# A change to a kernel

A Trainium2 kernel in Tile. Each change is traced through the code before it is run; then its result is given, and at the end why.

## The inputs

From the reference program:

~~~python
D_MODEL = 1024
BATCH = 1
SEQ = 256
DEPTH = 1
HEAD_DIM = 64
NSA_HEADS = 8
NSA_KV_GROUPS = 2
NSA_REP = NSA_HEADS // NSA_KV_GROUPS
CMP_BLOCK = 32
CMP_STRIDE = 16
CMP_HIDDEN = 128
SLC_BLOCK = 64
SLC_TOP = 16
NSA_WINDOW = 512
NSA_QBLOCK = 64
FORCE_SCORE = 1.0e4
DIL_CONFIGS = ((128, 1), (512, 4), (2048, 16))
DIL_GROUPS = 3
DIL_HEADS_PER_GROUP = 4
DIL_HEADS = DIL_GROUPS * DIL_HEADS_PER_GROUP
DIL_QBLOCK = 128
D_FF = 2816
CONV_WIDTH = 3
RMS_EPS = 1e-6
NEG_INF = -1e30
D_IN = (NSA_HEADS * HEAD_DIM + 6 * NSA_KV_GROUPS * HEAD_DIM + 3 * NSA_HEADS
        + 3 * DIL_HEADS * HEAD_DIM + 2 * D_MODEL)
kernel_name = "hybrid_nsa_dilated_gated_merge"
_drawn_inputs = setup_inputs
def setup_inputs(seed: int = 0) -> dict:
    key = jax.random.key(seed)
    ks = jax.random.split(key, 20)
    f = jnp.float32
    dh = HEAD_DIM
    def nrm(k, shape, scale):
        return jax.random.normal(k, shape, f) * scale
    return {
        "x": jax.random.normal(ks[0], (BATCH, SEQ, D_MODEL), f),
        "g_mix": 1.0 + nrm(ks[1], (DEPTH, D_MODEL), 0.01),
        "w_in": nrm(ks[2], (DEPTH, D_MODEL, D_IN), D_MODEL ** -0.5),
        "pe_cmp_k": nrm(ks[3], (DEPTH, CMP_BLOCK, dh), 0.1),
        "w_cmp_k1": nrm(ks[4], (DEPTH, CMP_BLOCK * dh, CMP_HIDDEN), (CMP_BLOCK * dh) ** -0.5),
        "w_cmp_k2": nrm(ks[5], (DEPTH, CMP_HIDDEN, dh), CMP_HIDDEN ** -0.5),
        "pe_cmp_v": nrm(ks[6], (DEPTH, CMP_BLOCK, dh), 0.1),
        "w_cmp_v1": nrm(ks[7], (DEPTH, CMP_BLOCK * dh, CMP_HIDDEN), (CMP_BLOCK * dh) ** -0.5),
        "w_cmp_v2": nrm(ks[8], (DEPTH, CMP_HIDDEN, dh), CMP_HIDDEN ** -0.5),
        "w_proj_nsa": nrm(ks[9], (DEPTH, NSA_HEADS * dh, D_MODEL), (NSA_HEADS * dh) ** -0.5),
        "w_proj_dil": nrm(ks[10], (DEPTH, DIL_HEADS_PER_GROUP * dh, D_MODEL), (DIL_HEADS_PER_GROUP * dh) ** -0.5),
        "w_out": nrm(ks[11], (DEPTH, D_MODEL, D_MODEL), D_MODEL ** -0.5),
        "g_ffn": 1.0 + nrm(ks[12], (DEPTH, D_MODEL), 0.01),
        "w_up": nrm(ks[13], (DEPTH, D_MODEL, 2 * D_FF), D_MODEL ** -0.5),
        "conv_w": nrm(ks[14], (DEPTH, CONV_WIDTH, D_FF), CONV_WIDTH ** -0.5),
        "conv_b": nrm(ks[15], (DEPTH, D_FF), 0.01),
        "w_down": nrm(ks[16], (DEPTH, D_FF, D_MODEL), D_FF ** -0.5),
        "g_final": 1.0 + nrm(ks[17], (D_MODEL,), 0.01),
    }
def setup_inputs(seed=0):
    import zlib
    import numpy as np
    out = dict(_drawn_inputs(seed))
    spreads = {}
    factors = {'g_mix': 8.0,
     'pe_cmp_k': 8.0,
     'pe_cmp_v': 9.743,
     'g_ffn': 30.866,
     'conv_b': 41.613,
     'g_final': 33.064}
    for name, (base, spread) in spreads.items():
        noise = np.random.default_rng([zlib.crc32(name.encode()), seed]).standard_normal(out[name].shape)
        drawn = base * np.exp(spread * noise) if base else spread * noise
        out[name] = __import__('jax').numpy.asarray(drawn.astype(out[name].dtype))
    for name, factor in factors.items():
        out[name] = (out[name] * factor).astype(out[name].dtype)
    return out
~~~

## The kernel

This version passes the check below. Parts that the changes do not touch are left out, as marked.

~~~python
from contextlib import ExitStack
import numpy as np
import concourse.bass as bass
import concourse.bacc as bacc
import concourse.masks as masks
import concourse.tile as tile
from concourse import mybir
from concourse.bass_utils import run_bass_kernel_spmd
F32 = mybir.dt.float32
F32R = mybir.dt.float32r
I32 = mybir.dt.int32
AF = mybir.ActivationFunctionType
OP = mybir.AluOpType
PSUM = bass.MemoryType.PSUM
S = 256
# ... lines 16 to 26 left out
SLOPE_B = [float(s) for s in (2.0 ** (-8.0 * np.arange(1, 13) / 12)).astype(np.float32)]
DIL = [((0, 0), (2, 0)), ((1, 0), (0, 1)), ((2, 1), (1, 1)), ((0, 2), (2, 2)), ((1, 2), (0, 3)), ((2, 3), (1, 3))]
INS = ["x", "g_mix", "w_in", "pe_cmp_k", "w_cmp_k1", "w_cmp_k2", "pe_cmp_v", "w_cmp_v1", "w_cmp_v2",
       "w_proj_nsa", "w_proj_dil", "w_out", "g_ffn", "w_up", "conv_w", "conv_b", "w_down", "g_final"]
def blocks(w):
# ... lines 32 to 39 left out
    for c in (1304, 2072):
        cols = [(c + (4 * g + s) * 64, c + (4 * g + s) * 64 + 64) for pair in DIL for g, s in pair]
# ... lines 42 to 46 left out
    for j in range(NF + LAG):
        if j < NF:
            b += [kc(wu, (c, c + 256)) for c in (j * 256, DFF + j * 256)]
        if j >= LAG:
            b.append(kc(wd[(j - LAG) * 256:(j - LAG + 1) * 256], (0, D)))
    return [m.reshape(128, -1) for m in b]
def small(w):
    def t(v):
        return v.reshape(-1, 128).T
    return np.concatenate([t(w["g_mix"]), t(w["g_ffn"]), t(w["conv_b"]), t(w["conv_w"]), t(w["pe_cmp_k"]),
                           t(w["pe_cmp_v"]), w["w_cmp_k2"][0], w["w_cmp_v2"][0]], axis=1)
class Unit:
    def __init__(self, n, mm, evac=None, split=None, pre=None):
        self.n, self.mm, self.evac, self.split, self.pre = n, mm, evac, split, pre
        self.raw = self.hi = self.lo = None
def build(ctx, tc, a, out):
    nc = tc.nc
    V, A, P, T = nc.vector, nc.scalar, nc.gpsimd, nc.tensor
    const = ctx.enter_context(tc.tile_pool(name="const", bufs=1))
    wraw = ctx.enter_context(tc.tile_pool(name="wraw", bufs=3))
    wsp = ctx.enter_context(tc.tile_pool(name="wsp", bufs=3))
    ps = ctx.enter_context(tc.tile_pool(name="ps", bufs=2, space=PSUM))
    ctx.enter_context(tc.manual_schedule())
    def pd(shape, tag="d"):
        return ps.tile([128] + shape, F32, name="ps_" + tag, tag=tag, bufs=1 if tag == "s" else 2)
    xT = const.tile([128, 8, S], F32, name="xT")
    sm_ = const.tile([128, 264], F32, name="small")
    ident = const.tile([128, 128], F32, name="ident")
    masks.make_identity(nc, ident)
# ... lines 76 to 84 left out
    def split_hi(u, c0=0, c1=None):
        c1 = c1 or u.n
        A.activation(u.hi[:, c0:c1], u.raw[:, c0:c1], AF.Copy)
# ... lines 88 to 110 left out
    def parts(groups, w_stationary=True, start=True, stop=True):
        banks = set()
        for (bank, po, ks) in groups:
            for (wh, wl, xh, xl) in ks:
                for x in (xh, xl):
                    l, r = (wh, x) if w_stationary else (x, wh)
                    T.matmul(po, l, r, start=start and bank not in banks, stop=False, skip_group_check=True)
                    banks.add(bank)
        for (bank, po, ks) in groups:
            for n, (wh, wl, xh, xl) in enumerate(ks):
                l, r = (wl, xh) if w_stationary else (xh, wl)
                T.matmul(po, l, r, start=False, stop=stop and n == len(ks) - 1, skip_group_check=True)
# ... lines 123 to 126 left out
    hTh = const.tile([128, 8, S], F32R, name="hTh")
    hTl = const.tile([128, 8, S], F32R, name="hTl")
# ... lines 129 to 132 left out
    def split_x(kt, g):
        A.activation(hTh[:, kt], xT[:, kt], AF.Copy, scale=g[:, kt:kt + 1])
        V.scalar_tensor_tensor(hTl[:, kt], xT[:, kt], g[:, kt:kt + 1], hTh.bitcast(F32)[:, kt],
                               op0=OP.mult, op1=OP.subtract)
    def mean_sq(acc, tag):
        p = pd([2], tag)
        for t in range(2):
            T.matmul(p[:, t:t + 1], acc[:, t * 128:(t + 1) * 128], inv_d, start=True, stop=True)
        return p
    def rstd_of(p, name):
        rs = const.tile([128, 2], F32, name=name)
        A.activation(rs, p, AF.Identity, bias=epsc)
        P.tensor_tensor(out=rs, in0=rs, in1=nhalf, op=OP.pow)
        return rs
    def rows_of(rs, name, tag):
        p = pd([S], tag)
        for t in range(2):
            T.matmul(p[:, t * 128:(t + 1) * 128], rs[:, t:t + 1].to_broadcast([128, 128]), ident,
                     start=True, stop=True)
        R = const.tile([128, S], F32, name=name)
        A.activation(R, p, AF.Copy)
# ... lines 154 to 156 left out
    st = ExitStack()
    att = st.enter_context(tc.tile_pool(name="att", bufs=1))
    qa = att.tile([128, 4, S], F32, name="qa")
    Vn = att.tile([128, 2, 280], F32, name="Vn")
    qb = att.tile([128, 6, S], F32, name="qb")
    kb = att.tile([128, 6, S], F32, name="kb")
    vb = att.tile([128, 2, 3, 256], F32, name="vb")
    QS = att.tile([128, 8, S], F32R, name="QS")
    KH = att.tile([128, 2, 2, S], F32R, name="KH")
    KL = att.tile([128, 2, S], F32R, name="KL")
    XC = att.tile([128, 4, 520], F32R, name="XC", tag="MB")
    gates = att.tile([128, 2, 24], F32, name="gates")
    oah = att.tile([128, 4, S], F32R, name="oah")
    oal = att.tile([128, 4, S], F32R, name="oal")
    obh = att.tile([128, 2, S], F32R, name="obh")
    obl = att.tile([128, 2, S], F32R, name="obl")
    rt = {}
    def mmT(u, tiles, k, xh, xl, tag="d"):
        p = pd([len(tiles), S], tag)
        wh, wl = w3(u, k)
        parts([(0, p[:, i], [(wh[:, kt, c * 128:c * 128 + 128], wl[:, kt, c * 128:c * 128 + 128], xh[:, kt], xl[:, kt])
                             for kt in range(k)]) for i, c in enumerate(tiles)])
# ... lines 179 to 181 left out
    def mm_chunks(chunks, hooks=()):
        def f(u):
            hk = dict(hooks)
            u.p = pd([2, S])
            wh, wl = w3(u, 8)
            k0 = 0
            for n in chunks:
                for q, (l, r) in enumerate(((wh, hTh), (wl, hTh), (wh, hTl))):
                    for i in range(2):
                        for kt in range(k0, k0 + n):
                            T.matmul(u.p[:, i], l[:, kt, i * 128:i * 128 + 128], r[:, kt],
                                     start=kt == 0 and i == 0 and q == 0, stop=kt == 7 and q == 2,
                                     skip_group_check=True)
# ... lines 195 to 198 left out
    def mm_nat(u, n):
        wh, wl = w3(u, 8)
        if 2 * n <= 512:
            p = pd([2, n])
            u.p = [p[:, 0], p[:, 1]]
        else:
            p = pd([2, 512], "s")
# ... lines 206 to 210 left out
    def ev_cmp(u):
        R = rt["R"]
        t = att.tile([128, 2, 2, 128], F32, name="E", tag="E", bufs=2)
        f = att.tile([128, 4, 256], F32, name="PT", tag="PT", bufs=2)
        for i in range(2):
            p = u.p[:, i].rearrange("p (s two) -> p two s", two=2)
            Rv = R.rearrange("p (s two) -> p two s", two=2)
            for g in range(2):
                for par in range(2):
                    V.tensor_tensor(out=t[par * 64:par * 64 + 64, i, g, :], in0=p[g * 64:g * 64 + 64, par],
                                    in1=Rv[g * 64:g * 64 + 64, par], op=OP.mult)
            for hf in range(2):
                P.tensor_tensor(out=f[:, 2 * i + hf].rearrange("p (c m) -> p c m", m=8),
                                in0=t[:, i].rearrange("p g (c m) -> p (g c) m", m=8),
                                in1=peT[:, None, i * 16 + hf * 8:i * 16 + hf * 8 + 8].to_broadcast([128, 32, 8]),
                                op=OP.add)
        xr["f"] = f
    def split_cmp(i):
        f = xr["f"][:, 2 * i:2 * i + 2]
        hi, lo = XC[:, 2 * i:2 * i + 2, 0:256], XC[:, 2 * i:2 * i + 2, 256:512]
        A.activation(hi, f, AF.Copy)
        P.tensor_sub(lo, f, XC.bitcast(F32)[:, 2 * i:2 * i + 2, 0:256])
    def mm_first(u):
        split_tiles(units[2])
        split_range(units[2], 0, 1120)
        ps_ = [pd([2, S]) for _ in range(2)]
        k0 = 0
        for n in CHUNKS:
            for v in range(2):
# ... lines 240 to 242 left out
                for q, (l, r) in enumerate(((wh, hTh), (wl, hTh), (wh, hTl))):
                    for i in range(2):
                        for kt in range(k0, k0 + n):
                            T.matmul(u.p[:, i], l[:, kt, i * 128:i * 128 + 128], r[:, kt],
                                     start=kt == 0 and i == 0 and q == 0, stop=kt == 7 and q == 2,
                                     skip_group_check=True)
# ... lines 249 to 252 left out
    units.append(Unit(2048, mm_first, ev_cmp))
    def ev_k(dst, lo, n=2, scale=None):
        def f(u):
            if scale is None:
                V.tensor_tensor(out=dst[:, lo:lo + n], in0=u.p, in1=bc(rt["R"], n), op=OP.mult)
            else:
                V.scalar_tensor_tensor(dst[:, lo:lo + n], u.p, scale, bc(rt["R"], n), op0=OP.mult, op1=OP.mult)
# ... lines 260 to 263 left out
    def ev_ka(u):
        k = att.tile([128, 2, S], F32, name="E", tag="E", bufs=2)
        V.tensor_tensor(out=k, in0=u.p, in1=bc(rt["R"], 2), op=OP.mult)
        for g in range(2):
            h = slice(g * 64, g * 64 + 64)
            o = slice(64 - g * 64, 128 - g * 64)
            A.activation(KH[h, g], k[h], AF.Copy)
            V.tensor_sub(KL[h], k[h], KH.bitcast(F32)[h, g])
            A.activation(KH[o, g], k[h], AF.Copy)
    units.append(Unit(2048, lambda u: None, ev_ka))
# ... lines 274 to 277 left out
    def w1_hi(u):
        for i in range(2):
            d, _, r = w1_parts(u, i)
            A.activation(d[:, :, 0], r, AF.Copy)
# ... lines 282 to 285 left out
    def mm_w1(i):
        def f(u):
            if i == 0:
                rt["ph"] = pd([2, 2, 128])
            p = rt["ph"]
            for m in range(16):
# ... lines 292 to 294 left out
                T.matmul(p[0:64, i].rearrange("p h c -> p (h c)"), x, w[:, m % 8], start=m == 0, stop=m == 15,
                         skip_group_check=True)
        return f
    def ev_v(u):
        for t in range(2):
            A.activation(Vn[:, t, :], u.p[t], AF.Copy, scale=rt["rs"][:, t:t + 1])
    def gates_of():
        A.activation(gates, Vn[:, :, 256:280], AF.Exp, scale=-1.0)
        V.tensor_scalar(gates, gates, 1.0, None, op0=OP.add)
        V.reciprocal(gates, gates)
    units.append(Unit(2240, lambda u: mm_nat(u, 280), ev_v))
    def q_parts(i):
        for g in range(2):
            h = slice(g * 64, g * 64 + 64)
            o = slice(64 - g * 64, 128 - g * 64)
            q = slice(g * 4 + 2 * i, g * 4 + 2 * i + 2)
            A.activation(QS[h, q], qa[h, 2 * i:2 * i + 2], AF.Copy)
            V.tensor_sub(QS[o, q], qa[h, 2 * i:2 * i + 2], QS.bitcast(F32)[h, q])
    units.append(Unit(2048, mm_plain, ev_k(qa, 0, scale=-0.125)))
    units.append(Unit(2048, mm_w1(0), split=(w1_hi, w1_lo)))
    units.append(Unit(2048, mm_plain, ev_k(qa, 2, scale=-0.125)))
    units.append(Unit(2048, mm_w1(1), split=(w1_hi, w1_lo)))
    for i in range(3):
        units.append(Unit(2048, mm_plain, ev_k(qb, 2 * i, scale=-0.125)))
    for i in range(3):
        units.append(Unit(2048, mm_plain, ev_k(kb, 2 * i)))
    def ev_vb(i):
        def f(u):
            for t in range(2):
                A.activation(vb[:, t, i, :], u.p[t], AF.Copy, scale=rt["rs"][:, t:t + 1])
        return f
    for i in range(3):
        units.append(Unit(2048, lambda u: mm_nat(u, 256), ev_vb(i)))
    ML = {}
    def ev_ml(i):
        def f(u):
            ab = i // 4
            if i % 4 == 0:
                ML[ab] = att.tile([128, 8, S], F32, name="ML%d" % ab, tag="MA" if ab == 0 else "MB")
            ev_k(ML[ab], 2 * (i % 4))(u)
        return f
    for i in range(8):
        units.append(Unit(2048, mm_plain, ev_ml(i)))
    mixh, mixl = [], []
    def mix_out(i, h):
        if h == 0:
            mixh.append(att.tile([128, 4, S], F32R, name="mixh", tag="E", bufs=2))
            mixl.append(att.tile([128, 4, S], F32R, name="mixl", tag="PT", bufs=2))
        hs = slice(4 * i + 2 * h, 4 * i + 2 * h + 2)
        ho = slice(2 * h, 2 * h + 2)
        m = ML[0][:, hs]
        V.tensor_tensor(out=m, in0=m, in1=ML[1][:, hs], op=OP.add)
        A.activation(mixh[i][:, ho], m, AF.Copy)
        V.tensor_sub(mixl[i][:, ho], m, mixh[i].bitcast(F32)[:, ho])
    def mm_pd(u):
        for h in range(4):
            p = mmT(u, [2 * h, 2 * h + 1], 2, obh, obl, "do"[h % 2])
            mB = ML[1][:, 2 * h:2 * h + 2]
            V.tensor_tensor(out=mB, in0=p, in1=mB, op=OP.mult)
            if h % 2:
                mix_out(0, h // 2)
    def mm_pn(i):
        def f(u):
            for h in range(2):
                p = mmT(u, [2 * h, 2 * h + 1], 4, oah, oal)
                m = ML[0][:, 4 * i + 2 * h:4 * i + 2 * h + 2]
                V.tensor_tensor(out=m, in0=p, in1=m, op=OP.mult)
# ... lines 362 to 364 left out
    units.append(Unit(2048, mm_pn(0)))
    units.append(Unit(2048, mm_pd))
    units.append(Unit(2048, mm_pn(1)))
    def mm_out(u):
        u.p = pd([2, S], "o")
        wh, wl = w3(u, 8)
        for k in range(4):
            for q, (l, r) in enumerate(((wh, mixh), (wl, mixh), (wh, mixl))):
                for i in range(2):
                    for kt in (2 * k, 2 * k + 1):
                        T.matmul(u.p[:, i], l[:, kt, i * 128:i * 128 + 128], r[kt // 4][:, kt % 4],
                                 start=kt == 0 and i == 0 and q == 0, stop=k == 3 and q == 2, skip_group_check=True)
    def ev_out(c):
        def f(u):
            x = xT[:, 2 * c:2 * c + 2]
            V.tensor_tensor(out=x, in0=x, in1=u.p, op=OP.add)
            for k in range(2):
                split_x(2 * c + k, G2)
            if c == 0:
                rt["sqs"] = att.tile([128, 4, 2, S], F32, name="sqs", tag="MA")
            sq = rt["sqs"][:, c]
            P.tensor_tensor(out=sq, in0=x, in1=x, op=OP.mult)
            if c:
                P.tensor_tensor(out=sq, in0=sq, in1=rt["sq"], op=OP.add)
            rt["sq"] = sq
            if c == 3:
                rt["acc2"] = const.tile([128, S], F32, name="acc2")
                P.tensor_tensor(out=rt["acc2"], in0=sq[:, 0], in1=sq[:, 1], op=OP.add)
        return f
    for c in range(4):
        units.append(Unit(2048, mm_out, ev_out(c)))
    ffn = {}
    def ev_u(j):
        def f(u):
            f_ = ffn["pool"]
            U = f_.tile([128, 2, S + 2], F32, name="U", tag="U", bufs=2)
            V.memset(U[:, :, 0:2], 0.0)
            V.tensor_tensor(out=U[:, :, 2:], in0=u.p, in1=bc(rt["R2"], 2), op=OP.mult)
            C = f_.tile([128, 2, S], F32, name="C", tag="C", bufs=2)
            for c in range(2):
                t = 2 * j + c
                A.activation(C[:, c], U[:, c, 2:], AF.Identity, scale=CW(2, t), bias=CB[:, t:t + 1])
            for w in (1, 0):
                for c in range(2):
                    t = 2 * j + c
                    V.scalar_tensor_tensor(C[:, c], U[:, c, w:w + S], CW(w, t), C[:, c], op0=OP.mult, op1=OP.add)
            ffn["C", j] = C
        return f
    def pre_g(j):
        def f(u):
            C = ffn["C", j]
            A.activation(C, C, AF.Gelu_apprx_tanh)
            V.tensor_tensor(out=C, in0=C, in1=bc(rt["R2"], 2), op=OP.mult)
        return f
    def ev_g(j):
        def f(u):
            f_ = ffn["pool"]
            M = f_.tile([128, 2, S], F32, name="M", tag="M", bufs=2)
            V.tensor_tensor(out=M, in0=u.p, in1=ffn["C", j], op=OP.mult)
            ffn["M", j] = M
        return f
    def post_g(j):
        def f():
            f_ = ffn["pool"]
            M = ffn["M", j]
            h = f_.tile([128, 2, S], F32R, name="ah", tag="ah", bufs=4)
            l = f_.tile([128, 2, S], F32R, name="al", tag="al", bufs=4)
            A.activation(h, M, AF.Copy)
# ... lines 433 to 442 left out
    def mm_down(j):
        def f(u):
            if j == 0:
                s2 = pd([2, 512], "s")
                ta = pd([512], "t")
                tb = pd([512], "t")
# ... lines 449 to 465 left out
    for j in range(NF + LAG):
        if j < NF:
            units.append(Unit(2048, mm_up(j, 0), ev_u(j)))
            units.append(Unit(2048, mm_up(j, 1), ev_g(j), pre=pre_g(j)))
        if j >= LAG:
            units.append(downs[j - LAG])
# ... lines 472 to 475 left out
    tabs = {}
# ... lines 477 to 483 left out
    def tables_pool2():
# ... lines 485 to 489 left out
        bi = att.tile([128, 257], I32, name="bi", tag="TB", bufs=2)
        P.iota(bi[:, 0:256], pattern=[[-1, 256]], base=256, channel_multiplier=1)
        P.iota(bi[:, 256:257], pattern=[[0, 1]], base=0, channel_multiplier=1)
        for j in range(4):
            for g in range(2):
                P.tensor_scalar(TC[:, :, j, g, :], cb, SLOPE_A[g * 4 + j], None, op0=OP.mult)
# ... lines 496 to 499 left out
        TA = att.tile([128, 8, 256], F32, name="TA", tag="MA")
        tabs.update(TC=TC, TA=TA, cb=cb, bi=bi)
    def tables_dve():
        M01 = att.tile([128, 2, 16], F32, name="M01")
        V.tensor_scalar(M01, tabs["cb"], 0.0, None, op0=OP.is_ge)
        pi = att.tile([128, 512], I32, name="pi", tag="TB", bufs=2)
        bi = tabs["bi"]
        for i, r in enumerate((4, 16)):
            V.tensor_scalar(pi[:, i * 256:i * 256 + 256], bi[:, 0:256], r - 1, None, op0=OP.bitwise_and)
        V.tensor_scalar(pen[:, 2:4].rearrange("p a b -> p (a b)"), pi, 0.0, BIG, op0=OP.is_gt, op1=OP.mult)
# ... lines 510 to 514 left out
        tabs.update(M01=M01, mg=mg)
# ... lines 516 to 518 left out
    def table(out, slope, kind):
        V.scalar_tensor_tensor(out, base, slope, pen[:, kind], op0=OP.mult, op1=OP.add)
    def nsa_tables(j):
        for h in (j, j + 4):
            table(tabs["TA"][:, h], SLOPE_A[h], 0)
    cmp_ = {}
    def cmp_sum():
        S2 = att.tile([64, 2, 128], F32, name="S2", tag="c1")
        p = rt["ph"][0:64]
        A.activation(S2, p[:, :, 0], AF.Copy)
        V.tensor_tensor(out=S2, in0=p[:, :, 1], in1=S2, op=OP.add)
        cmp_["S2"] = S2
    def cmp_fold():
        cmp_["cm"] = pd([512], "o")
        p = cmp_["cm"][:, 0:64].rearrange("p (i c) -> p i c", i=2)
        for i in range(2):
            T.matmul(p[:, i], cmp_["S2"][:, i], tabs["E2"], start=True, stop=True)
    def cmp_gelu():
        w = att.tile([128, 3, 64], F32, name="gl")
        x, y, e = w[:, 0], w[:, 1], w[:, 2]
        A.activation(x, cmp_["cm"][:, 0:64], AF.Copy)
        V.tensor_tensor(out=y, in0=x, in1=x, op=OP.mult)
        V.tensor_scalar(y, y, 0.044715, 1.0, op0=OP.mult, op1=OP.add)
        V.tensor_tensor(out=y, in0=y, in1=x, op=OP.mult)
        V.tensor_scalar(y, y, -50.0, None, op0=OP.max)
        A.activation(e, y, AF.Exp, scale=-2.0 * float(np.sqrt(2.0 / np.pi)))
        V.tensor_scalar(e, e, 1.0, None, op0=OP.add)
        V.reciprocal(e, e)
        hk = att.tile([128, 32], F32, name="hk")
        hv = att.tile([128, 4, 32], F32, name="hv")
        V.tensor_tensor(out=hk, in0=x[:, 0:32], in1=e[:, 0:32], op=OP.mult)
        V.tensor_tensor(out=hv, in0=x[:, None, 32:64].to_broadcast([128, 4, 32]),
                        in1=e[:, None, 32:64].to_broadcast([128, 4, 32]), op=OP.mult)
        cmp_["hk"], cmp_["hv"] = hk, hv
    def cmp_kv():
        p = cmp_["cm"][:, 64:224]
        for g in range(2):
            T.matmul(p[g * 64:g * 64 + 64, 0:32], w2[:, 0, :], cmp_["hk"], start=True, stop=True)
        T.matmul(p[:, 64:128], cmp_["hv"].rearrange("p r c -> p (r c)"), w2[:, 1, :], start=True, stop=True)
        cmp_["pkv"] = p
    def cmp_kv_ev():
        p = cmp_["pkv"]
        kc = cmp_["kc"]
        for g in range(2):
            V.tensor_copy(kc[g * 64:g * 64 + 64, g * 16:g * 16 + 16], p[g * 64:g * 64 + 64, g * 16:g * 16 + 16])
        vc = att.tile([128, 2, 64], F32, name="vc")
        for g in range(2):
            V.tensor_scalar(vc[:, g, :], p[:, 64:128], tabs["mg"][:, g:g + 1], None, op0=OP.mult)
        cmp_["vc"] = vc
    class Cmp:
        def qk(self):
            p = cmp_["cm"][:, 256:512].rearrange("p (t j c) -> p t j c", t=2, j=4)
            for t in range(2):
                for j in range(4):
                    T.matmul(p[:, t, j], qa[:, j, t * 128:(t + 1) * 128], cmp_["kc"], start=True, stop=True)
            self.p = p
        def sm(self):
            E = att.tile([128, 2, 8, 16], F32, name="Ec", tag="c1")
            st_ = att.tile([128, 3, 2, 8], F32, name="cst")
            mn, dn, f = st_[:, 0], st_[:, 1], st_[:, 2]
            V.tensor_tensor(out=E, in0=self.p.rearrange("p t j (g c) -> p t (j g) c", g=2),
                            in1=tabs["TC"].rearrange("p t j g c -> p t (j g) c"), op=OP.add)
            V.tensor_reduce(out=mn, in_=E, op=OP.min, axis=mybir.AxisListType.X)
            V.tensor_tensor(out=E, in0=E, in1=mn[:, :, :, None].to_broadcast([128, 2, 8, 16]), op=OP.subtract)
            A.activation(E, E, AF.Exp, scale=-1.0)
            self.E, self.dn, self.f = E, dn, f
        def sm2(self):
            E, dn, f = self.E, self.dn, self.f
            for t in range(2):
                V.tensor_tensor(out=E[:, t], in0=E[:, t], in1=tabs["M01"][:, t, None, :].to_broadcast([128, 8, 16]),
                                op=OP.mult)
            V.tensor_reduce(out=dn, in_=E, op=OP.add, axis=mybir.AxisListType.X)
            V.tensor_scalar(dn, dn, 1e-30, None, op0=OP.max)
            V.reciprocal(dn, dn)
            for t in range(2):
                V.tensor_tensor(out=f[:, t].rearrange("p (j g) -> p j g", g=2),
                                in0=dn[:, t].rearrange("p (j g) -> p j g", g=2),
                                in1=gates[:, t].rearrange("p (g j b) -> p j g b", g=2, j=4)[:, :, :, 0], op=OP.mult)
            V.tensor_tensor(out=E, in0=E, in1=f[:, :, :, None].to_broadcast([128, 2, 8, 16]), op=OP.mult)
        def tr(self):
            p = pd([S], "t")
            for t in range(2):
                T.transpose(p[:, t * 128:(t + 1) * 128], self.E[:, t].rearrange("p h c -> p (h c)"), ident)
            self.pt = p
        def te(self):
            pT = att.tile([128, S], F32, name="pcT")
            V.tensor_copy(pT, self.pt)
            cmp_["pT"] = pT
        def pv(self):
            pass
        def fin(self):
# ... lines 610 to 755 stand in the diff
    loaded = 3
    u0, u1 = units[0], units[1]
    def load_to(n):
        nonlocal loaded
        while loaded < min(n, len(units)):
            load_unit(units[loaded])
            loaded += 1
    for u in (u0, u1):
        u.raw = wraw.tile([128, UW], F32, name="raw", tag="raw")
        split_tiles(u)
    wm = att.tile([128, 512], F32, name="PT", tag="PT", bufs=2)
    V.memset(wm, 0.0)
    nc.scalar.dma_start(sm_, a["small"])
    pre = att.tile([128, 1], F32, name="pre")
    A.activation(pre, wm[:, 0:1], AF.Exp)
    pw = pd([512], "t")
    for n in (512, 512):
        T.matmul(pw[:, :n], wm[:, :128], wm[:, :n], start=True, stop=True)
    k0 = 0
    for n in CHUNKS:
        nc.sync.dma_start(xT[:, k0:k0 + n], a["xT"][:, k0:k0 + n])
        for u in (u0, u1):
            load_range(u, k0 * 256, (k0 + n) * 256)
        k0 += n
    kc0 = att.tile([128, 32], F32, name="kc0")
    V.memset(kc0, 0.0)
    cmp_["kc"] = kc0
    for i in range(4):
        V.memset(XC.bitcast(F32)[:, i, 512:520], 0.0)
    E2 = att.tile([64, 32], F32, name="E2")
    V.tensor_tensor(out=E2, in0=ident[0:64, 0:32], in1=ident[0:64, 32:64], op=OP.add)
    tabs["E2"] = E2
    tables_pool1()
    units[2].raw = wraw.tile([128, UW], F32, name="raw", tag="raw")
    for c in (0, 1120):
        load_range(units[2], c, c + 1120)
    sq1 = att.tile([128, 8, S], F32, name="sq1", tag="MA")
    k0 = 0
    for n in CHUNKS:
        for kt in range(k0, k0 + n):
            split_x(kt, G1)
        for u in (u0, u1):
            split_range(u, k0 * 256, (k0 + n) * 256)
        k0 += n
    for c in range(4):
        q = sq1[:, 2 * c:2 * c + 2]
        P.tensor_tensor(out=q, in0=xT[:, 2 * c:2 * c + 2], in1=xT[:, 2 * c:2 * c + 2], op=OP.mult)
        if c:
            P.tensor_tensor(out=q, in0=q, in1=sq1[:, 2 * c - 2:2 * c], op=OP.add)
# ... lines 805 to 813 stand in the diff
    for i, u in enumerate(units):
        load_to(i + LA)
        for it in at(i - 3):
            it.fin()
        for it in at(i - 2):
            it.te()
        for it in at(i - 1):
            it.sm()
        if i == 8:
            cmp_gelu()
        if i != 1:
            lo_of(i + 1)
        for it in at(i - 1):
            it.sm2()
        if i == 4:
            q_parts(0)
        if i == 5:
            gates_of()
        if i == 7:
# ... lines 833 to 840 stand in the diff
        if i == NFIRST:
            st.close()
            ffn["pool"] = ctx.enter_context(tc.tile_pool(name="ffn", bufs=1))
            gf = ffn["pool"].tile([128, D], F32, name="gf")
            nc.scalar.dma_start(gf, bass.AP(tensor=a["g_final"].tensor, offset=a["g_final"].offset,
                                            ap=[[0, 128], [1, D]]))
            X = ffn["pool"].tile([128, 2, D], F32, name="X")
            sq = ffn["pool"].tile([128, 512], F32, name="sq")
        if 24 <= i <= 26:
            hi_of(i + 2)
        u.mm(u)
        if i == 1:
            rt["R"] = rows_of(rt["rs"], "R", "o")
            u0.evac(u0)
        if not 24 <= i <= 26 and i:
            hi_of(i + 2)
        if i == 1:
            u1.evac(u1)
            split_cmp(0)
# ... lines 860 to 866 stand in the diff
        if i == 9:
            q_parts(1)
        if i == NFIRST + 1:
            rt["R2"] = rows_of(rt["rs2"], "R2", "o")
            units[NFIRST].evac(units[NFIRST])
        if post:
            post.pop()()
        if u.pre:
            u.pre(u)
        if u.evac and i not in (0, 1, NFIRST):
            u.evac(u)
        if u.pre:
            post.append(post_g(len([q for q in units[:i] if q.pre])))
        for it in at(i - 2):
            it.pv()
        for it in at(i - 1):
            it.tr()
        for it in at(i):
            it.qk()
        if i == 7:
# ... lines 887 to 894 stand in the diff
            p = pd([512], "o")
            for c in range(4):
                T.transpose(p[:, c * 128:c * 128 + 128], xT[:, 4 * h + c, t * 128:(t + 1) * 128], ident)
            A.activation(X[:, t, h * 512:(h + 1) * 512], p, AF.Copy)
    ss3 = const.tile([128, 5], F32, name="ss3")
    rs3 = const.tile([128, 2], F32, name="rs3")
    nss = 0
    for ch in range(2):
        for t in range(2):
            for j in (NF - 2, NF - 1):
                mm_down_part(downs[j], j, [(t, ch)])
            r = rs3[:, t:t + 1]
            w = 256 if ch and t else 512
            cols = range(ch * 512, ch * 512 + 512, w)
            for c in cols:
                xs = X[:, t, c:c + w]
                V.tensor_tensor(out=xs, in0=xs, in1=ffn["y"][t][ch][:, c % 512:c % 512 + w], op=OP.add)
            for c in cols:
                ss = ss3[:, nss:nss + 1]
                nss += 1
                xs = X[:, t, c:c + w]
                if c == 768:
                    V.tensor_tensor_reduce(out=sq[:, w:2 * w], in0=xs, in1=xs, scale=1.0 / D, scalar=0.0,
                                           op0=OP.mult, op1=OP.add, accum_out=ss)
                else:
                    A.activation(sq[:, :w], xs, AF.Square, scale=1.0 / 32, accum_out=ss)
                P.tensor_tensor(out=r, in0=r if ch else epsc, in1=ss, op=OP.add)
            if ch:
                P.tensor_tensor(out=r, in0=r, in1=nhalf[:, 0:1], op=OP.pow)
            for c in cols:
                xs = X[:, t, c:c + w]
                V.tensor_tensor(out=xs, in0=xs, in1=gf[:, c:c + w], op=OP.mult)
            if ch:
                o = out[0, t * 128:(t + 1) * 128]
                c = 384 if t else 640
                V.tensor_scalar(X[:, t, c:], X[:, t, c:], r, None, op0=OP.mult)
                nc.sync.dma_start(o[:, c:], X[:, t, c:])
                A.activation(X[:, t, :c], X[:, t, :c], AF.Copy, scale=r)
                (nc.scalar if t else nc.sync).dma_start(o[:, :c], X[:, t, :c])
def kernel(**inputs):
    nc = bacc.Bacc("TRN2", target_bir_lowering=False, num_devices=1)
    arrays, aps = {}, {}
    w = {name: np.asarray(inputs[name]) for name in INS}
    laid = {"xT": np.ascontiguousarray(w["x"][0].T.reshape(8, 128, S).transpose(1, 0, 2)),
            "small": np.ascontiguousarray(small(w)),
            "wts": np.concatenate([b.reshape(-1) for b in blocks(w)]),
            "g_final": np.ascontiguousarray(w["g_final"])}
    for name, v in laid.items():
        arrays[f"in_{name}_dram"] = v
        aps[name] = nc.dram_tensor(f"in_{name}_dram", v.shape, mybir.dt.from_np(v.dtype), kind="ExternalInput").ap()
    out = nc.dram_tensor("out_0_dram", (1, S, D), F32, kind="ExternalOutput").ap()
    with tile.TileContext(nc) as tc, ExitStack() as ctx:
        build(ctx, tc, aps, out)
    r = run_bass_kernel_spmd(nc, [arrays], core_ids=[0])
    return r.results[0]["out_0_dram"]
~~~

## The check

Each version is built for the chip and then run in the instruction-level simulator with its race detector on. The run must end, and the outputs must be finite and agree with the reference within bounds. A version can fail by a data race, a semaphore race, a deadlock, NaN or inf, wrong values, a read of memory that it has not written, or a refusal by the build. The simulator fills memory that was never written with NaN and refuses most reads of bytes that still belong to an earlier tile. Tile gives a tile its slot at its first write; tiles of one tag take their slots in the order in which the code first writes them, while other ready work may be reordered; a deadlock over slots is found when the kernel is built. The race detector takes semaphore waits and drains, with what follows from them, as order. Queue order serves between TensorE's matmuls and transposes, except in the row-tile case below; on another engine it does not order a compute instruction's write after an earlier compute instruction's read, whatever the distance. It also counts as data races, when nothing orders them, two engines on one PSUM bank and 32-partition quadrant, reads included; two matmuls from different row tiles of one tiling mode into one bank and quadrant; and two Pool instructions in which different Q7 cores both read or both write the same 16 partitions, the cores being counted from each operand's start partition. A wait on an engine's compute instruction covers its earlier compute instructions. Most reads of SBUF or PSUM bytes last written under another tensor's name are refused, padding included.

## Change 1, to the kernel above

~~~diff
--- before.py
+++ after.py
@@ -610,146 +610,166 @@
             pass
     oA, oB = {}, {}
     class Nsa:
-        def __init__(self, j, t):
-            self.j, self.t, self.nk = j, t, 128 * (t + 1)
+        def __init__(self, js, t):
+            self.js, self.t, self.nk = js, t, 128 * (t + 1)
+            self.n = 4 * len(js)
         def qk(self):
-            j, t, nk = self.j, self.t, self.nk
+            js, t, nk = self.js, self.t, self.nk
             self.s = pd([2, 512], "s")
-            o = [self.s[:, g, :2 * nk].rearrange("p (b k) -> p b k", b=2) for g in range(2)]
-            q = [QS[:, g * 4 + j, t * 128:(t + 1) * 128] for g in range(2)]
-            for g in range(2):
-                T.matmul(o[g], q[g], KH[:, g, :, :nk], start=True, stop=False)
-            for g in range(2):
-                h = slice(g * 64, g * 64 + 64)
-                T.matmul(o[g], q[g][h], KL[h, :, :nk], start=False, stop=True)
+            w = 2 * nk
+            for c, j in enumerate(js):
+                o = [self.s[:, g, c * w:c * w + w].rearrange("p (b k) -> p b k", b=2) for g in range(2)]
+                q = [QS[:, g * 4 + j, t * 128:(t + 1) * 128] for g in range(2)]
+                for g in range(2):
+                    T.matmul(o[g], q[g], KH[:, g, :, :nk], start=c == 0, stop=False, skip_group_check=True)
+                for g in range(2):
+                    h = slice(g * 64, g * 64 + 64)
+                    T.matmul(o[g], q[g][h], KL[h, :, :nk], start=False, stop=True, skip_group_check=True)
         def sm(self):
-            j, t, nk = self.j, self.t, self.nk
+            js, t, nk, n = self.js, self.t, self.nk, self.n
             E = att.tile([128, 1024], F32, name="E", tag="E", bufs=2)
-            self.E = E[:, :4 * nk].rearrange("p (a k) -> p a k", a=4)
-            st_ = att.tile([128, 12], F32, name="ast", tag="ast", bufs=2)
-            mn, dn, f = st_[:, 0:4], st_[:, 4:8], st_[:, 8:12]
-            if t == 1 and j:
-                nsa_tables(j)
-            for g in range(2):
-                for b in range(2):
-                    i = 2 * g + b
-                    V.tensor_tensor_reduce(out=self.E[:, i], in0=self.s[:, g, b * nk:(b + 1) * nk],
-                                           in1=tabs["TA"][:, g * 4 + j, 256 - nk:256], scale=1.0, scalar=3e38,
-                                           op0=OP.add, op1=OP.min, accum_out=mn[:, i:i + 1])
-            for i in range(4):
+            self.E = E[:, :n * nk].rearrange("p (a k) -> p a k", a=n)
+            st_ = att.tile([128, 24], F32, name="ast", tag="ast", bufs=2)
+            mn, dn = st_[:, 0:n], st_[:, 8:8 + n]
+            for c, j in enumerate(js):
+                if t == 1:
+                    nsa_tables(j)
+                for g in range(2):
+                    for b in range(2):
+                        i = 4 * c + 2 * g + b
+                        V.tensor_tensor_reduce(out=self.E[:, i],
+                                               in0=self.s[:, g, (2 * c + b) * nk:(2 * c + b + 1) * nk],
+                                               in1=tabs["TA"][:, g * 4 + j, 256 - nk:256], scale=1.0, scalar=3e38,
+                                               op0=OP.add, op1=OP.min, accum_out=mn[:, i:i + 1])
+            for i in range(n):
                 A.activation(self.E[:, i], self.E[:, i], AF.Exp, bias=mn[:, i:i + 1], scale=-1.0,
                              accum_out=dn[:, i:i + 1])
             self.st = st_
         def sm2(self):
-            j, t, nk = self.j, self.t, self.nk
-            dn, f = self.st[:, 4:8], self.st[:, 8:12]
+            js, t, n = self.js, self.t, self.n
+            dn, f = self.st[:, 8:8 + n], self.st[:, 16:16 + n]
             V.tensor_scalar(dn, dn, 1e-30, None, op0=OP.max)
             V.reciprocal(dn, dn)
-            gt = gates[:, t].rearrange("p (g j b) -> p g j b", g=2, j=4)[:, :, j, 1:3]
-            V.tensor_tensor(out=f.rearrange("p (g b) -> p g b", g=2), in0=dn.rearrange("p (g b) -> p g b", g=2),
-                            in1=gt, op=OP.mult)
-            for i in range(4):
+            for c, j in enumerate(js):
+                gt = gates[:, t].rearrange("p (g j b) -> p g j b", g=2, j=4)[:, :, j, 1:3]
+                V.tensor_tensor(out=f[:, 4 * c:4 * c + 4].rearrange("p (g b) -> p g b", g=2),
+                                in0=dn[:, 4 * c:4 * c + 4].rearrange("p (g b) -> p g b", g=2), in1=gt, op=OP.mult)
+            for i in range(n):
                 V.tensor_scalar(self.E[:, i], self.E[:, i], f[:, i:i + 1], None, op0=OP.mult)
         def tr(self):
-            n = self.nk // 128
+            self.sl = [(c, k, b, g) for c in range(len(self.js)) for k in range(self.nk // 128)
+                       for b in range(2) for g in range(2)]
             self.pt = []
-            sl = [(g, b, k) for k in range(n) for b in range(2) for g in range(2)]
-            for q in range(n):
+            for q in range(2):
                 p = pd([4, 128], "t")
-                for i, (g, b, k) in enumerate(sl[4 * q:4 * q + 4]):
-                    T.transpose(p[:, i], self.E[:, 2 * g + b, k * 128:(k + 1) * 128], ident)
+                for i, (c, k, b, g) in enumerate(self.sl[4 * q:4 * q + 4]):
+                    T.transpose(p[:, i], self.E[:, 4 * c + 2 * g + b, k * 128:(k + 1) * 128], ident)
                 self.pt.append(p)
         def te(self):
-            n = self.nk // 128
             self.PT = att.tile([128, 8, 128], F32, name="PT", tag="PT", bufs=2)
-            for q in range(n):
-                if q == 0:
-                    A.activation(self.PT[:, 0:4], self.pt[0], AF.Copy)
-                else:
-                    V.tensor_copy(self.PT[:, 4:8], self.pt[1])
+            A.activation(self.PT[:, 0:4], self.pt[0], AF.Copy)
+            V.tensor_copy(self.PT[:, 4:8], self.pt[1])
         def pv(self):
-            j, t = self.j, self.t
-            if t == 1:
-                oA[j] = pd([S], "o")
-            n = self.nk // 128
-            i = 0
-            for k in range(n):
-                for b in range(2):
-                    for g in range(2):
-                        T.matmul(oA[j][g * 64:g * 64 + 64, t * 128:(t + 1) * 128],
-                                 Vn[:, k, b * 128 + g * 64:b * 128 + g * 64 + 64], self.PT[:, i],
-                                 start=t == 1 and i < 2, stop=False, skip_group_check=True)
-                        i += 1
-            if t == 0 and j:
-                cmp_pv(j)
+            js, t = self.js, self.t
+            first = t == 1 and js[0] % 2 == 0
+            if first:
+                oA[js[0] // 2] = pd([2, S], "o")
+            o = oA[js[0] // 2]
+            def cmp_pv(j):
+                T.matmul(o[:, j % 2], cmp_["vc"][j * 32:j * 32 + 32].rearrange("p g d -> p (g d)"),
+                         cmp_["pT"][j * 32:j * 32 + 32, :], start=False, stop=True, skip_group_check=True,
+                         tile_position=(j * 32, 0))
+            if t == 0:
+                cmp_pv(js[0])
+            for i, (c, k, b, g) in enumerate(self.sl):
+                T.matmul(o[g * 64:g * 64 + 64, js[c] % 2, t * 128:(t + 1) * 128],
+                         Vn[:, k, b * 128 + g * 64:b * 128 + g * 64 + 64], self.PT[:, i],
+                         start=first and i < 2, stop=False, skip_group_check=True)
+            if t == 0:
+                cmp_pv(js[1])
         def fin(self):
-            if self.t == 0 and self.j:
-                nsa_out(self.j)
-    def cmp_pv(j):
-        T.matmul(oA[j], cmp_["vc"][j * 32:j * 32 + 32].rearrange("p g d -> p (g d)"),
-                 cmp_["pT"][j * 32:j * 32 + 32, :], start=False, stop=True, skip_group_check=True,
-                 tile_position=(j * 32, 0))
-    def nsa_out(j):
-        A.activation(oah[:, j], oA[j], AF.Copy)
-        V.tensor_sub(oal[:, j], oA[j], oah.bitcast(F32)[:, j])
+            if self.t == 0:
+                j = self.js[0]
+                o = oA[j // 2]
+                A.activation(oah[:, j:j + 2], o, AF.Copy)
+                V.tensor_sub(oal[:, j:j + 2], o, oah.bitcast(F32)[:, j:j + 2])
+    GRP = [(0, 1, 2), (2, 0, 1)]
     class Dil:
-        def __init__(self, s, t):
-            self.s, self.t, self.nk = s, t, 128 * (t + 1)
+        def __init__(self, ss, t):
+            self.ss, self.t, self.nk = ss, t, 128 * (t + 1)
         def qk(self):
-            s, t, nk = self.s, self.t, self.nk
-            pf = pd([2, 512], "s")
-            self.ps = pf.rearrange("p b c -> p (b c)")[:, :768].rearrange("p (g k) -> p g k", g=3)[:, :, :nk]
-            for g in (0, 2, 1):
-                i = [(g, s) in pair for pair in DIL].index(True)
-                h = DIL[i].index((g, s)) * 64
-                T.matmul(self.ps[:, g], qb[h:h + 64, i, t * 128:(t + 1) * 128], kb[h:h + 64, i, :nk],
+            ss, t, nk = self.ss, self.t, self.nk
+            pf = pd([2, 512], "s").rearrange("p b c -> p (b c)")
+            self.ps = [pf[:, 0:768].rearrange("p (g k) -> p g k", g=3)[:, :, :nk]]
+            if t == 0:
+                self.ps.append(pf[:, 256:1024].rearrange("p (g k) -> p g k", g=3)[:, :, 128:])
+            todo = []
+            for c, s in enumerate(ss):
+                for q, g in enumerate(GRP[s % 2]):
+                    i = [(g, s) in pair for pair in DIL].index(True)
+                    todo.append((i, DIL[i].index((g, s)), c, q))
+            if t == 0:
+                todo.sort()
+            else:
+                todo = [todo[q] for q in (0, 2, 1)]
+            for i, up, c, q in todo:
+                h = up * 64
+                T.matmul(self.ps[c][:, q], qb[h:h + 64, i, t * 128:(t + 1) * 128], kb[h:h + 64, i, :nk],
                          start=True, stop=True)
         def sm(self):
-            s, t, nk = self.s, self.t, self.nk
+            ss, t, nk = self.ss, self.t, self.nk
             E = att.tile([128, 1024], F32, name="E", tag="E", bufs=2)
-            self.E = E[:, :3 * nk].rearrange("p (g k) -> p g k", g=3)
-            st_ = att.tile([128, 12], F32, name="ast", tag="ast", bufs=2)
-            mn, dn = st_[:, 0:1], st_[:, 4:5]
-            if t == 1:
-                tabs["TB"] = att.tile([128, 3, 256], F32, name="TB", tag="TB", bufs=2)
-                for g in range(3):
-                    table(tabs["TB"][:, g], SLOPE_B[g * 4 + s], g + 1)
-            V.tensor_tensor_reduce(out=self.E, in0=self.ps, in1=tabs["TB"][:, :, 256 - nk:256], scale=1.0,
-                                   scalar=3e38, op0=OP.add, op1=OP.min, accum_out=mn)
-            A.activation(self.E, self.E, AF.Exp, bias=mn, scale=-1.0, accum_out=dn)
-            self.dn = dn
+            self.E = E[:, :3 * len(ss) * nk].rearrange("p (c g k) -> p c g k", c=len(ss), g=3)
+            st_ = att.tile([128, 24], F32, name="ast", tag="ast", bufs=2)
+            self.dn = st_[:, 8:8 + len(ss)]
+            for c, s in enumerate(ss):
+                mn = st_[:, c:c + 1]
+                if t == 1:
+                    tabs["TB", s] = att.tile([128, 3, 256], F32, name="TB", tag="TB", bufs=2)
+                    for q, g in enumerate(GRP[s % 2]):
+                        table(tabs["TB", s][:, q], SLOPE_B[g * 4 + s], g + 1)
+                V.tensor_tensor_reduce(out=self.E[:, c], in0=self.ps[c], in1=tabs["TB", s][:, :, 256 - nk:256],
+                                       scale=1.0, scalar=3e38, op0=OP.add, op1=OP.min, accum_out=mn)
+                A.activation(self.E[:, c], self.E[:, c], AF.Exp, bias=mn, scale=-1.0, accum_out=self.dn[:, c:c + 1])
         def sm2(self):
             dn = self.dn
             V.tensor_scalar(dn, dn, 1e-30, None, op0=OP.max)
             V.reciprocal(dn, dn)
-            V.tensor_scalar(self.E, self.E, dn, None, op0=OP.mult)
+            for c in range(len(self.ss)):
+                V.tensor_scalar(self.E[:, c], self.E[:, c], dn[:, c:c + 1], None, op0=OP.mult)
         def tr(self):
-            n = self.nk // 128
-            self.sl = [(g, k) for k in range(n) for g in range(3)]
+            self.sl = [(c, k, q) for k in range(self.nk // 128) for q in range(3) for c in range(len(self.ss))]
             self.pt = []
-            for i in range(0, len(self.sl), 4):
+            for i in range(0, 6, 4):
                 p = pd([4, 128], "t")
-                for q, (g, k) in enumerate(self.sl[i:i + 4]):
-                    T.transpose(p[:, q], self.E[:, g, k * 128:(k + 1) * 128], ident)
+                for n, (c, k, q) in enumerate(self.sl[i:i + 4]):
+                    T.transpose(p[:, n], self.E[:, c, q, k * 128:(k + 1) * 128], ident)
                 self.pt.append(p)
         def te(self):
             self.PT = att.tile([128, 8, 128], F32, name="PT", tag="PT", bufs=2)
-            n = len(self.sl)
-            A.activation(self.PT[:, 0:min(4, n)], self.pt[0][:, :min(4, n)], AF.Copy)
-            if n > 4:
-                V.tensor_copy(self.PT[:, 4:n], self.pt[1][:, :n - 4])
+            A.activation(self.PT[:, 0:4], self.pt[0], AF.Copy)
+            V.tensor_copy(self.PT[:, 4:6], self.pt[1][:, :2])
         def pv(self):
-            s, t = self.s, self.t
-            if s % 2 == 0 and t == 1:
-                oB[s // 2] = pd([S], "o")
-            o = oB[s // 2]
-            h = slice((s % 2) * 64, (s % 2) * 64 + 64)
-            for i, (g, k) in enumerate(self.sl):
-                T.matmul(o[h, t * 128:(t + 1) * 128], vb[:, k, g, s * 64:s * 64 + 64], self.PT[:, i],
-                         start=i == 0, stop=i == len(self.sl) - 1, skip_group_check=True)
+            ss, t = self.ss, self.t
+            mine = {s: [(self.PT[:, i], k, GRP[s % 2][q]) for i, (c, k, q) in enumerate(self.sl) if ss[c] == s]
+                    for s in ss}
+            if t == 1:
+                if ss[0] % 2 == 0:
+                    oB["held"] = mine
+                    return
+                mine = {**oB["held"], **mine}
+                oB[ss[0] // 2] = pd([S], "o")
+            o = oB[ss[0] // 2]
+            n = 3 * (t + 1)
+            for i in range(n):
+                for s, sl in mine.items():
+                    pt, k, g = sl[i]
+                    h = slice((s % 2) * 64, (s % 2) * 64 + 64)
+                    T.matmul(o[h, t * 128:(t + 1) * 128], vb[:, k, g, s * 64:s * 64 + 64], pt,
+                             start=i == 0, stop=i == n - 1, skip_group_check=True)
         def fin(self):
-            if self.s % 2 and self.t == 0:
-                j = self.s // 2
+            if self.t == 0:
+                j = self.ss[0] // 2
                 A.activation(obh[:, j], oB[j], AF.Copy)
                 V.tensor_sub(obl[:, j], oB[j], obh.bitcast(F32)[:, j])
     LA = 5
@@ -805,9 +825,9 @@
     rt["acc1"] = sq1[:, 0]
     P.tensor_tensor(out=rt["acc1"], in0=sq1[:, 6], in1=sq1[:, 7], op=OP.add)
     items = {9: [Cmp()]}
-    seq = [Nsa(j, t) for j in range(4) for t in (1, 0)] + [Dil(s, t) for s in range(4) for t in (1, 0)]
+    seq = [c(h, t) for c in (Nsa, Dil) for q in (0, 2) for h, t in (((q,), 1), ((q + 1,), 1), ((q, q + 1), 0))]
     for n, it in enumerate(seq):
-        items.setdefault(6 + n, []).append(it)
+        items.setdefault(10 + n, []).append(it)
     def at(i):
         return items.get(i, [])
     post = []
@@ -833,8 +853,6 @@
             cmp_sum()
         if i == 9:
             cmp_kv_ev()
-        if i == 12:
-            nsa_out(0)
         if i in (23, 24):
             m = ML[i - 23]
             A.activation(m, m, AF.Sigmoid)
@@ -860,7 +878,6 @@
             split_cmp(1)
         if i == 4:
             tables_pool2()
-            nsa_tables(0)
         if i == 8:
             tables_dve()
             tables_pool3()
@@ -887,8 +904,6 @@
             cmp_fold()
         if i == 8:
             cmp_kv()
-        if i == 11:
-            cmp_pv(0)
         if i - NFIRST in (4, 5, 6, 9):
             q = min(i - NFIRST - 4, 3)
             t, h = q // 2, q % 2
~~~

### Trace

1. The hunks, in diff order.
   - `Nsa` takes a tuple `js`: one head at t=1, two at t=0. This alters the layout of PSUM tag "s", and of the E and "ast" tiles.
   - `Nsa.tr`/`te`/`pv` use list `sl`; `oA` becomes one `[2, S]` tile of tag "o" per head pair; `cmp_pv` moves inside `pv`.
   - `fin` evacuates two heads at once into `oah`, `oal`.
   - `Dil` takes `ss`, gains `GRP`, lays scores out in two interleaved views of "s", keys `tabs["TB", s]`, and holds PT from one item to the next.
   - `seq` shrinks to 12 items, starting at 10.
   - `nsa_out(0)`, `nsa_tables(0)` and `cmp_pv(0)` in the loop are removed.

2. Nsa scores. At t=1, nk=256 and w=512, so c=0 fills bank g. At t=0, w=256: c=0 takes columns 0–255 and c=1 takes 256–511 of bank g. Does c=1, with `start=c == 0` false, add to stale data? The c=0 start clears the bits of the whole bank in all four quadrants, and c=0 sets only columns 0–255, so c=1 overwrites first and its KL matmul then adds. The K=64 KL matmuls put row tile 0 in bank 0 and row tile 64 in bank 1 only. This layout holds.

3. Nsa softmax. n is 4 or 8, and E holds n·nk = 1024 both ways. In `st_`, mn is 0:n, dn starts at 8 and f at 16, so n=8 ends at 24, the tile width. The index `4 * c + 2 * g + b` is used alike in the reduction, the scaling and the transposes. Both cases give eight transposes in two PSUM tiles, so `te` reads only written slices.

4. Who writes TA with `nsa_tables(0)` gone? `if t == 1: nsa_tables(j)` now covers j=0, before the first read in item 10's `sm` at i=11. The t=0 items follow their t=1 items. TA shares "MA" with `ML[0]`, first written by `ev_ml(0)`, which is unit 16: the printed appends give three units, then q/w1 at 3–6, qb 7–9, kb 10–12, vb 13–15. The last TA read is item 15's `sm`, at the top of i=16, before that trip's `u.evac(u)`. The slot passes on in code order.

5. The "o" accumulator of Nsa. Item 10 starts with i=0 (g=0) and i=1 (g=1), clearing the bank in quadrants 0–1 and 2–3. Later matmuls of head 0 add. Item 11 writes columns 384–511 with clear bits, so its first matmuls overwrite. Item 12 does `cmp_pv(0)` over columns 0–255 (overwrite in 0–127, add in 128–255), then its PV matmuls, then `cmp_pv(1)` over 256–511, all of it already written. Values are complete. `vc` comes at i=9 and `pT` from Cmp's `te` at i=11, both before item 12's `pv` at i=14.

6. Do the two `cmp_pv` calls collide? They use 32-row tiles at rows 0 and 32 in one bank and all quadrants. Eight K=128 matmuls stand between them, using every row and another tiling mode. Those share row groups with both, which plausibly chains them, though the Trainium skill does not state that a mode change drains. This stays possible, not certain.

7. Slots of "o": `cm` is last read at i=10; `oA[0]` runs i=12 to its `fin` at i=15; `oA[1]` starts in i=15's `pv` and ends at i=18; `oB[0]` runs i=19 to 21; `oB[1]` runs i=22 to 24. At most two are live. `mm_pn(0)` at unit 24 finds `oah` done, and `mm_pd` at 25 finds `obh` done.

8. The held PT. Item 16's PT is written at i=18 and kept by `oB["held"] = mine`; item 17's is written at i=19, and that trip's `pv` reads both. Item 18's PT, first written at i=20, takes item 16's slot after its last read. Two slots suffice. TB for s=0 (i=17) and s=1 (i=18) are both read at i=19; s=2 comes at i=20. No cycle over slots appears.

9. Dil scores at t=0, with ss=(0,1). From `DIL`, (0,0), (1,0) and (2,1) are lower halves (row 0); (2,0), (0,1) and (1,1) are upper (row 64). View 0 puts s=0's g=0 and g=1 at columns 0 and 256, bank 0, and g=2 at 512, bank 1. View 1 puts s=1's `GRP[1] = (2, 0, 1)` at columns 384, 640 and 896: g=2 in bank 0, g=0 and g=1 in bank 1. Bank 0 gets row tile 0 only, and bank 1 row tile 64 only. The permutation fits this case.

10. Dil scores at t=1. Only view 0, `pf[:, 0:768]`, exists, with 256 columns per q: q=0 and q=1 lie in bank 0, q=2 in bank 1. For s=0: g=0 and g=1 are both row 0, and g=2 is row 64. That is consistent. For s=1, `GRP[1]` gives q=0 → g=2, i=2, up=0, row 0, columns 0–255; q=1 → g=0, i=1, up=1, row 64, columns 256–511; q=2 → g=1, row 64, columns 512–767. So bank 0 receives a matmul from row tile 0 and one from row tile 64, both K=64, M=128, over all four quadrants.

11. Does anything order those two? The issue order is `todo[q] for q in (0, 2, 1)`: q0 (row 0), q2 (row 64, bank 1), q1 (row 64, bank 0). q2 precedes q1 on its own row tile, yet q2 is of the same tiling mode and occupies other rows than q0, so it does not separate q0 from q1. The Trainium skill's PSUM page says that different row tiles must not access one bank at the same time, that software must synchronise them, and that such writes raise a collision. Tile gives two TensorE instructions only queue order, and no wait is printed between them. In the old code s=1 had g=0 and g=1 (row 64) in bank 0 and g=2 (row 0) in bank 1, so this pair is new. s=3 repeats it: (2,3) is row 0, (0,3) is row 64.

12. The rest of Dil: E uses 768 columns both ways; six transposes fill 4+2 slots, and `te` reads four and two. `pv` uses K=128, and each head's start clears only its own two quadrants, leaving t=1 data in place. Values agree through `GRP[s % 2][q]`.

13. Weighing: layouts, slots and accumulation bits close. The pair in item 17's `qk` (s=1, t=1) is unordered on every schedule and falls under the detector's row-tile rule; the `cmp_pv` pair is a lesser doubt of the same kind. The forecast is a data race in a PSUM bank.

Verdict before the run: it fails with a data race (chance of passing: 9 in 100).

### Result

The version failed with a data race.

~~~text
PsumBankConflict: PSUM bank conflict (core 0): PE WRITE(ps_o_1057) and the earlier PE WRITE(ps_o_1057) both use PSUM bank 5, partitions 0-31, and nothing orders them: the earlier instruction is PE instruction #738 and engine PE is only synchronized with PE instructions through #685. PSUM collision: two Tensor Engine matmuls from different row tiles (stationary operands at SBUF partitions 0 and 32, tiling mode 32x128) write the same PSUM bank quadrant (partitions 0-127 and 0-127) without ordering. The PE array runs different row tiles of one tiling mode concurrently; on trn2 this is NRT error 1004 (PSUM_COLLISION) at 4 or more fp32 columns per matmul and silently wrong sums at 1-2 columns.
Prior Instruction I-1277 :  PE Matmult out=[dt.float32@ps_o_1057_set:[[512, 128], [1, 256]]] in=[dt.float32@pcT_889_set:[[256, 32], [1, 256]], dt.float32@vc_740_set:[[128, 32], [1, 128]]] start_tensor_calc=False stop_tensor_calc=True tile_size=(32, 128) tile_position=(0, 0) 
Current Instruction I-1286 :  PE Matmult out=[dt.float32@ps_o_1057_set+256:[[512, 128], [1, 256]]] in=[dt.float32@pcT_889_set+8192:[[256, 32], [1, 256]], dt.float32@vc_740_set+4096:[[128, 32], [1, 128]]] start_tensor_calc=False stop_tensor_calc=True tile_size=(32, 128) tile_position=(32, 0)  update:S[PE_49]+=10
~~~

## Trying a fix

Step 6 met this pair: I-1277, PE #738, is `cmp_pv(0)` on row tile 0; I-1286 is `cmp_pv(1)` on row tile 32, with PE synchronized only through #685. Issuing the even head one item earlier makes the `PT` wait between them cover the first. Step 11's `Dil` pair also needs separate banks.

~~~diff
--- before.py
+++ after.py
@@ -680,6 +680,6 @@
                          cmp_["pT"][j * 32:j * 32 + 32, :], start=False, stop=True, skip_group_check=True,
                          tile_position=(j * 32, 0))
-            if t == 0:
-                cmp_pv(js[0])
+            if t == 1 and not first:
+                cmp_pv(js[0] - 1)
             for i, (c, k, b, g) in enumerate(self.sl):
                 T.matmul(o[g * 64:g * 64 + 64, js[c] % 2, t * 128:(t + 1) * 128],
@@ -701,5 +701,6 @@
             ss, t, nk = self.ss, self.t, self.nk
             pf = pd([2, 512], "s").rearrange("p b c -> p (b c)")
-            self.ps = [pf[:, 0:768].rearrange("p (g k) -> p g k", g=3)[:, :, :nk]]
+            lo = 256 * (ss[0] % 2)
+            self.ps = [pf[:, lo:lo + 768].rearrange("p (g k) -> p g k", g=3)[:, :, :nk]]
             if t == 0:
                 self.ps.append(pf[:, 256:1024].rearrange("p (g k) -> p g k", g=3)[:, :, 128:])
~~~

`cmp_pv(0)` now precedes item 12's transposes, whose copies into `PT` gate the matmuls before `cmp_pv(1)`; heads 2 and 3 follow suit. Columns 0-127 are overwritten, then accumulated. For odd `s` at t=1, row tile 0 keeps bank 0 and both row-64 matmuls take bank 1. `vc` and `pT` are ready by i=13. The risk left is a fault in later items that the first failure hid. Chance of passing: 86 in 100.

The patched version passed the check.

The run confirms that the patched version meets the check; it was not run on a chip. Both edits passed together, so the `Dil` hunk is not proven alone to be needed. The patch cures the fault: an existing wait between the two row tiles now covers the first, and each `Dil` bank gets one row tile. It keeps the paired tiles of the change and gives up only issuing `cmp_pv` of the even head beside item 12's and item 15's matmuls.

## Why change 1 failed

The rule that decides the case is in the Trainium skill's PSUM page: different row tiles must not write one bank at once, and software must order them. The check grants no queue order across row tiles of one tiling mode in one bank and quadrant.

Before change 1 each head had its own `oA[j] = pd([S], "o")`, and its `cmp_pv` was the only row-tiled matmul into that bank while the tile lived. Change 1 puts two heads into one `pd([2, S], "o")` bank and issues both `cmp_pv` calls, on row tiles 0 and 32, in one `pv` with no wait between them that covers the first.

For the `Dil` scores the same rule holds, and the old column order protected them: with s=1, g=0 and g=1 shared bank 0 and g=2 had bank 1.

On the chip, by the PSUM page's measurements, overlapping row tiles do harm. Whether these two would overlap across eight full-row matmuls is unclear; it was not run.

The trace in hindsight. The forecast of a data race was right, but it rested on another pair than the one reported: steps 10 and 11 decided it on the `Dil` scores, while the message names the `cmp_pv` pair that step 6 had found and left open.

Step 6's "plausibly chains them" was a guess; the checker counts the eight matmuls as no order. Step 1 errs on one harmless point: `Nsa.te` does not use `sl`, only `tr` and `pv` do.

Step 13's "lesser doubt" is false: this pair is reported first. Item 12's `pv` runs at i=14, item 17's `qk` only at i=17.

The `Dil` pair likely is a second fault, but no run shows it. The patched version lacks it, since odd heads now start at column 256.

To carry over. When a change packs several outputs into one PSUM bank, list every matmul into that bank by its row tile and the quadrants it writes; two row tiles of one tiling mode that write the same quadrant need an ordering wait or an explicit drain between them, or separate banks, and full-row matmuls issued between them do not satisfy this check.
